# A change to a kernel

A Trainium2 kernel in raw Bass. Each change is traced through the code before it is run; then its result is given, and at the end why.

## The inputs

From the reference program:

~~~python
D_MODEL = 1024
BATCH = 1
SEQ = 512
DEPTH = 1
D_MIX = D_MODEL
ATT_WIDTH = D_MIX // 2
POOL_WIDTH = D_MIX - ATT_WIDTH
HEAD_DIM = 64
N_HEADS = ATT_WIDTH // HEAD_DIM
IDX_HEADS = 4
IDX_DIM = 64
IDX_ROPE_DIM = 32
INDEX_TOPK = 256
POOL_WINDOWS = (2, 4, 8, 16)
N_POOL_GROUPS = len(POOL_WINDOWS)
POOL_CH = POOL_WIDTH // N_POOL_GROUPS
D_FF = 2816
ROPE_THETA = 10000.0
NORM_EPS = 1e-6
Q_BLOCK = 128
IN_SPLITS = (ATT_WIDTH, ATT_WIDTH, ATT_WIDTH, IDX_HEADS * IDX_DIM, IDX_DIM, IDX_HEADS, POOL_WIDTH)
IN_COLS = sum(IN_SPLITS)
GRID_W = 64
CTX_LEN = 256
A_HEADS = 8
A_KV_HEADS = 2
A_GROUPS = A_HEADS // A_KV_HEADS
B_HEADS = 8
B_KV_HEADS = 2
B_GROUPS = B_HEADS // B_KV_HEADS
WINDOW = 128
BLOCK = 128
CONV_WIDTH = 3
LN_EPS = 1e-5
QK_EPS = 1e-6
N_MOD = 6
DEEPNORM_ALPHA = (2.0 * DEPTH) ** 0.25
DEEPNORM_BETA = (8.0 * DEPTH) ** -0.25
OFF_QA = 0
OFF_KA = OFF_QA + A_HEADS * HEAD_DIM
OFF_VA = OFF_KA + A_KV_HEADS * HEAD_DIM
OFF_QB = OFF_VA + A_KV_HEADS * HEAD_DIM
def setup_inputs(seed=0):
    out = dict(first_inputs(seed))
    for name, value in second_inputs(seed + 1).items():
        if name != "x":
            out[name + "_2"] = value
    return out
def setup_inputs(seed=0):
    import zlib
    import numpy as np
    out = dict(_drawn_inputs(seed))
    spreads = {}
    factors = {'ffn1_norm': 4.541,
     'mix_norm': 3.858,
     'q_norm': 8.0,
     'k_norm': 8.0,
     'ffn2_norm': 7.579,
     'ctx_2': 8.0,
     'c_ctx_2': 4.854,
     'b_mod_2': 6.121,
     'b_in_2': 8.0,
     'attn_sink_2': 8.0,
     'q_norm_g_2': 8.0,
     'k_norm_g_2': 8.0,
     'w_branch_a_2': 2.715,
     'w_branch_b_2': 3.194,
     'ln1_b_2': 2.873,
     'conv_b_2': 8.0,
     'ln2_b_2': 2.851}
    for name, (base, spread) in spreads.items():
        noise = np.random.default_rng([zlib.crc32(name.encode()), seed]).standard_normal(out[name].shape)
        drawn = base * np.exp(spread * noise) if base else spread * noise
        out[name] = jnp.asarray(drawn.astype(out[name].dtype))
    for name, factor in factors.items():
        out[name] = (out[name] * factor).astype(out[name].dtype)
    return out
~~~

## The kernel

This version passes the check below. Parts that the changes do not touch are left out, as marked.

~~~python
from contextlib import ExitStack
import numpy as np
import concourse.bass as bass
from concourse import mybir
F32 = mybir.dt.float32
F32R = mybir.dt.float32r
I32 = mybir.dt.int32
ALU = mybir.AluOpType
ACT = mybir.ActivationFunctionType
AX_X = mybir.AxisListType.X
P = 128
D = 1024
S = 512
KT = D // P
ST = S // P
FF = 2816
NF = FF // P
CTX = 256
CT = CTX // P
HS = S // 2
DH = 64
NH = 8
ATT = NH * DH
NKV = 2
IDX_HEADS, IDX_DIM, IDX_ROT = 4, 64, 32
IDX_COLS = IDX_HEADS * IDX_DIM + IDX_DIM + IDX_HEADS
TOPK = min(256, S // 4)
# ... lines 28 to 30 left out
RMS_EPS, QK_EPS, LN_EPS = 1e-6, 1e-6, 1e-5
# ... lines 32 to 62 left out
    before = np.where(col >= row, np.float32(0), neg)
    after = np.where(col <= row, np.float32(0), neg)
# ... lines 65 to 70 left out
        for where, half in parts:
# ... lines 72 to 84 left out
        self.engine, self.sem, self.n, self.links = engine, sem, 0, 0
    def link(self, instruction):
        instruction.then_inc(self.sem, 1)
        self.n, self.links = self.n + 1, self.links + 1
        self.engine.wait_ge(self.sem, self.n)
# ... lines 90 to 111 left out
def _build(nc, t, stack):
    stages = []
    def stage(name, slabs, width, sources):
        base = sum(s["slabs"] for s in stages)
# ... lines 116 to 130 left out
    def rows(name, w, first, width, per):
        stage(name, KT // per, per * width, lambda i, j: [
# ... lines 133 to 141 stand in the diff
    rows("v", w_in, 2 * ATT, ATT, 2)
    columns("out1", t["w_out"][0], 0, KT)
    ffn("f2", t["ffn2_w_gate"][0], t["ffn2_w_up"][0], 0, t["ffn2_w_down"][0])
    for g in range(3):
        rows(f"proj{g}", w_in2, 512 * g, 512, 2)
    columns("gates", w_in2, 1536, 16)
    wa, wb = t["w_branch_a_2"][0], t["w_branch_b_2"][0]
    lower, upper = slice(0, DH), slice(DH, P)
    def paired_heads(w, half):
        return w.rearrange("(v k p) n -> v p k n", v=2, p=DH)[half]
    stage("merge", KT, SLAB, lambda i, j: [
        (c, paired_heads(w, half)[:, :, bass.ds((i * 4 + j) * P, P)], rows)
        for c, w in ((0, wa), (4, wb)) for half, rows in enumerate((lower, upper))])
    columns("out2", t["w_out_2"][0], 0, KT)
    ffn("f3", t["w_up_2"][0], t["w_up_2"][0], FF, t["w_down_2"][0])
    stage_of = {s["name"]: s for s in stages}
    nxt = {a["name"]: b for a, b in zip(stages, stages[1:])}
    by_act = {"idx", "pool", "q", "k", "v", "gates"}
    drain_base, totals = {}, {"v": KT, "a": 0}
# ... lines 161 to 164 left out
    def sb(name, cols, dt=F32):
        return stack.enter_context(nc.sbuf_tensor(name, [P, cols], dt))
    first_byte = {}
    def region(name, cols):
        first_byte[name] = (nc.sbuf_base, cols * 4)
        return stack.enter_context(nc.sbuf_tensor(name + "_room", [P, cols], F32))
    def at(name, where, cols, dt=F32):
        room, first = where
        base, size = first_byte[room]
# ... lines 174 to 194 left out
    ones = sb("ones", P)
# ... lines 196 to 198 left out
    acc = at("acc", ("stats", S), S)
    sq = at("sq", ("stats", 2 * S), S)
    rn = sb("rn", ST)
    small = sb("small", 4 * 64)
# ... lines 203 to 206 left out
    gain2 = sb("gain2", 2 * DH)
    region("rope", 4 * ST * DH + 512)
    ropeT = at("ropeT", ("rope", 0), 4 * ST * DH)
    biasx = at("biasx", ("rope", 4 * ST * DH), 512)
    sink = sb("sink", 2 * NH)
# ... lines 212 to 215 left out
    vA = at("vA", ("kv", 3072), (CT + ST) * NKV * DH)
    vB = at("vB", ("kv", 3840), (CT + ST) * NKV * DH)
# ... lines 218 to 244 left out
    tA = at("tA", ("free", 0), S)
# ... lines 246 to 250 left out
    kctx = at("kctx", ("kv", 0), 4 * P)
    rel = at("rel", ("free", 12 * S + 9 * P), 2 * S)
    qiT = at("qiT", ("hid", 0), 4 * S)
    kiT = at("kiT", ("hid", 4 * S), S)
# ... lines 255 to 300 left out
    ps = stack.enter_context(nc.psum_tensor("ps", [P, 8, 512], F32))
    def sem(name):
        return stack.enter_context(nc.semaphore(name))
# ... lines 304 to 313 left out
    hi_ready = sem("hi_ready")
    lo_ready = sem("lo_ready")
    slab_done = sem("slab_done")
    drained_v, drained_a = sem("drained_v"), sem("drained_a")
# ... lines 318 to 322 left out
    act_ready = sem("act_ready")
# ... lines 324 to 326 left out
    row_sum, rn_ready, row_bcast = sem("row_sum"), sem("rn_ready"), sem("row_bcast")
# ... lines 328 to 331 left out
    mod_half, mod_sum, mod_cols = sem("mod_half"), sem("mod_sum"), sem("mod_cols")
    ctx_T, ctx_drained, hc_ready = sem("ctx_T"), sem("ctx_drained"), sem("hc_ready")
    kctx_ready = sem("kctx_ready")
    idx_rot, idx_T, idx_cols, idx_keys, idx_qk, idx_rel, idx_rel_used = (sem(n) for n in (
        "idx_rot", "idx_T", "idx_cols", "idx_keys", "idx_qk", "idx_rel", "idx_rel_used"))
    qi_zero = sem("qi_zero")
# ... lines 338 to 368 left out
    def units1():
        for tile in range(ST):
            for head in range(NH):
                w = P * (tile + 1)
                half = (slice(0, DH), slice(DH, P))[head % 2]
                yield dict(W=w, bank=head % 4,
                           product=(qT1[half, (tile % 2 * 4 + head // 2) * P:][:, 0:P],
# ... lines 376 to 446 left out
    def highs_to(what, n):
        return HIGHS.index((what, n)) + 1
    ACC_TOTAL = [KT, 2 * KT, 3 * KT, 5 * KT, 6 * KT]
    MOD_FIRST = {("f1", 2): 4, ("f2", 0): 7, ("f2", 1): 11}
    CTX_SUMS = {("f1_down0", 1, 0): 0, ("f1_up1", 0, 0): 1, ("f1_up1", 2, 0): 2, ("f1_down1", 0, 1): 3}
    ACT_BEFORE = {"f1": 0, "f2": 2 * KT, "f3": 5 * KT}
# ... lines 453 to 458 stand in the diff
    X_LAST = (6, 4, 5, 7)
    blocks_of = [u["W"] // P for u in group1]
    BY_ACT = blocks_of
    V_TURNS = [sum(nb > a for nb, a in zip(blocks_of[:n], BY_ACT)) for n in range(len(blocks_of) + 1)]
    TILE_TURN = {NH * q - 4: q for q in range(1, ST)}
    TURN1_BANK = ((1, 3), (5, 7), (5, 6), (5, 7))
# ... lines 465 to 471 stand in the diff
    vec_sources = [("ffn1_norm", t["ffn1_norm"][0]), ("mix_norm", t["mix_norm"][0]), ("ffn2_norm", t["ffn2_norm"][0]),
                   ("b_mod", t["b_mod_2"][0]), ("b_gate", t["b_in_2"][0, 1536:]), ("ln1_g", t["ln1_g_2"][0]),
# ... lines 474 to 480 left out
    flat = ps[:].rearrange("p b n -> p (b n)")
# ... lines 482 to 494 left out
    def result(buf, T):
        tiles = buf[:, T // ST * 4 * S:][:, 0:4 * S].rearrange("p (k s) -> p k s", s=S)
# ... lines 497 to 506 left out
    def bank(b, w=512, first=0):
        return ps[:, b, first:first + w]
# ... lines 509 to 527 left out
    def rotate(E, link, v, tmp, heads, groups, half, cos, sin, last=None):
# ... lines 529 to 544 left out
        else:
            ins.then_inc(last, 1)
# ... lines 547 to 558 left out
    def _(sp):
# ... lines 560 to 562 left out
        for half in range(2):
# ... lines 564 to 567 left out
        def slab(st, i, j, first=False):
# ... lines 569 to 581 left out
        def slabs(st, first, end):
            def body(i):
                for j in range(SLOTS):
                    slab(st, i, j)
            if st["name"] == "merge":
                for i in range(first, end):
                    body(i)
            else:
                loop(sp, first, end, body)
        for st in stages:
# ... lines 592 to 621 left out
    def _(pool):
# ... lines 623 to 629 left out
        def lows(st, i, then=None, slots=range(SLOTS), halves=(0, 1)):
# ... lines 631 to 639 left out
        link = chain.link
# ... lines 641 to 667 left out
        def zero_halves(buf, w, done):
            heads = buf[:].rearrange("p (a b s) -> p a b s", b=2, s=w)
            G.memset(heads[upper, :, 0, :], 0.0).then_inc(done, 1)
            G.memset(heads[lower, :, 1, :], 0.0).then_inc(done, 1)
# ... lines 672 to 702 left out
        for st in stages:
# ... lines 704 to 722 left out
            else:
                if st["name"] == "merge":
                    pool.wait_ge(q2_rot, 1)
                    pool.wait_ge(lo_ready, (st["base"]) * 2)
                    G.memset(kLA[four(0), :].bitcast(F32), DH ** 0.5).then_inc(low_zero, 1)
# ... lines 728 to 735 stand in the diff
                if st["name"] == "merge":
                    lows(st, 0, slots=(0, 1))
                    G.memset(kLB[lower, :].bitcast(F32), 0.0).then_inc(low_zero, 1)
# ... lines 739 to 741 left out
                    for kv in range(NKV):
                        sink_added(0, kv)
                    for T, e in STEPS2:
# ... lines 745 to 748 left out
                        for kv in range(NKV):
# ... lines 750 to 778 left out
    def _(pe):
        def product(out, a, b, first, last):
            return nc.tensor.matmul(out, a, b, start=first, stop=last)
        def split_product(out, wh, wl, xh, xl, first, last):
# ... lines 783 to 792 stand in the diff
            for q in range(ST):
                mm = product(bank(b, P, q * P), rn[:, q:q + 1].broadcast_to([P, P]), ident, True, True)
            mm.then_inc(row_bcast, 1)
        def feature_tiles(name, opH, opL, ready, K=KT, drained=drained_v, after=None, late=None, peel=0, during=None, tail=None,
                          first=None, paired=False):
            st = stage_of[name]
            def body(i, js=range(SLOTS)):
                for j in js:
                    pe.wait_ge(drained, i * 4 + (drain_base[name] + j - 3))
                    for k in range(K):
                        if k in (0, K // 2):
                            pe.wait_ge(lo_ready, i * 8 + ((st["base"] + j) * 2 + (1 if k == 0 else 2)))
# ... lines 805 to 813 left out
                    mm.then_inc(slab_done, 1)
# ... lines 815 to 831 left out
        def slab_pair(name, ready, K, after=None):
            st, d0 = stage_of[name], drain_base[name]
            for ks in (range(K - 1), (K - 1,)):
                for j in range(2):
                    for k in ks:
                        if k == 0:
                            pe.wait_ge(lo_ready, (st["base"] + j + 1) * 2)
# ... lines 839 to 844 left out
                        if k == K - 1:
                            mm.then_inc(slab_done, 1)
                            if after:
                                after(0, j)
        def token_tiles(name, width, bank0, before, after=None, tiles=None, inside=None, bank_free=None):
            st = stage_of[name]
            before()
            for j in range(SLOTS):
                for kk in range(2):
                    k, a = 2 * j + kk, j * SLAB + kk * width
                    pe.wait_ge(lo_ready, (st["base"] + j) * 2 + kk + 1)
                    if tiles is not None:
                        pe.wait_ge(act_ready, tiles + k + 1)
                    for q in range(ST):
                        if bank_free and k == 0:
                            pe.wait_ge(bank_free[0], bank_free[1] + q + 1)
                        xh, xl = (b[:, k * S + q * P:k * S + (q + 1) * P] for b in (actH, actL))
                        o = bank(bank0 + q, width)
                        product(o, xh, wH[:, a:a + width], k == 0, False)
                        product(o, xl, wH[:, a:a + width], False, False)
                        mm = product(o, xh, wL[:, a:a + width], False, k == KT - 1)
                        if name == "v" and k == KT - 1 and q < ST - 1:
                            mm.then_inc(v_block, 1)
                    if inside and kk == 0:
                        inside(j)
                mm.then_inc(slab_done, 1)
                if after:
                    after(j)
# ... lines 873 to 989 left out
        def third_slabs():
            st, d0 = stage_of["f3_up0"], drain_base["f3_up0"]
            for half in range(2):
                for js in ((0, 1, 2), (3,)):
                    for k in range(KT):
                        for j in js:
                            if half == 0 and k == 0:
                                pe.wait_ge(drained_v, d0 + j - 3)
                            if half == 0 and k in (0, KT // 2):
                                pe.wait_ge(lo_ready, (st["base"] + j) * 2 + (1 if k == 0 else 2))
# ... lines 1000 to 1005 left out
                            if half == 1 and k == KT - 1:
                                mm.then_inc(slab_done, 1)
# ... lines 1008 to 1043 left out
        def mod_sums(i, ctx_too):
            pe.wait_ge(mod_half, (i + 1) * 2)
            if not isinstance(i, int) or i > 0:
                pe.wait_ge(mod_cols, i)
# ... lines 1048 to 1050 left out
        def context_turn():
            pe.wait_ge(ctx_in, 16)
            pe.wait_ge(mod_cols, 4)
            pe.wait_ge(stat_out, 1)
            pe.wait_ge(cols_ready, 1)
            for k in range(KT):
                for q in range(CT):
# ... lines 1058 to 1060 left out
        def mod_hook(name, n):
            def sums(i):
                if (name, n) == ("f1", 2) and isinstance(i, int) and i == 0:
                    pe.wait_ge(ctx_drained, KT)
                if (name, n) == ("f2", 1) and not (isinstance(i, int) and i == 0):
                    return
# ... lines 1067 to 1078 stand in the diff
                for q in range(CT):
# ... lines 1080 to 1095 stand in the diff
                a = q * IDX_COLS
                for pair in range(2):
                    nc.tensor.transpose(bank(4 + pair, P, q * P), pi[:, a + pair * P:a + (pair + 1) * P], ident)
                mm = nc.tensor.transpose(ps[0:IDX_DIM, 6, q * P:(q + 1) * P], pi[:, a + 2 * P:a + 2 * P + IDX_DIM], ident)
            mm.then_inc(idx_T, 1)
        def idx_score(n):
            q, head = n // IDX_HEADS + 1, n % IDX_HEADS
            if n == 0:
                pe.wait_ge(stat_out, 2)
                pe.wait_ge(qi_zero, 2)
                pe.wait_ge(idx_cols, 4)
                pe.wait_ge(idx_keys, 2)
            if n >= 4:
                pe.wait_ge(idx_rel, n - 3)
# ... lines 1110 to 1115 stand in the diff
            for k in range(KT):
                a = j * SLAB + k * P
                mm = split_product(bank(j), wH[:, a:a + P], wL[:, a:a + P], actH[:, k * S:(k + 1) * S],
# ... lines 1119 to 1131 stand in the diff
            pe.wait_ge(drained_a, drain_base["k"] + 4)
            pe.wait_ge(k_scaled, 1)
        def pool_product(g):
# ... lines 1135 to 1142 left out
            product(bank(POOL_BANK[g]), pool_w[:, g * P:(g + 1) * P], u_pool[:, g * S:(g + 1) * S],
# ... lines 1144 to 1175 left out
        def first_turn(j):
            if j == 2:
                pe.wait_ge(drained_a, drain_base["q"] + 4)
# ... lines 1179 to 1183 left out
        def logit_pair(n):
# ... lines 1185 to 1188 left out
            for u in group1[n:n + 2]:
                q, keys = u["product"]
                product(bank(u["bank"], u["W"]), q, keys, True, True).then_inc(att_qk, 1)
        def turn(n):
            pe.wait_ge(probs, n + 1)
            if n == 0:
                pe.wait_ge(drained_a, drain_base["v"] + 2)
# ... lines 1196 to 1203 left out
        def first_attention():
            def values(n):
# ... lines 1206 to 1208 left out
                if n == 0:
                    pe.wait_ge(drained_a, drain_base["v"] + 4)
# ... lines 1211 to 1263 left out
        def turned_logits(T, e, kv):
            i, a = STEP_OF[T, e], kv * (CTX + S) + key_blocks(T)[e] * P
            kH, kL, rows = (kHB, kLB, slice(0, P)) if wide(T) else (kHA, kLA, slice(0, DH + 5))
# ... lines 1267 to 1413 left out
        for before in LAST_VALUES[last_step(TILES2 - 1) + 1]:
# ... lines 1415 to 1454 left out
    def _(act):
        chain = Chain(act, a_step)
        link = chain.link
# ... lines 1458 to 1476 left out
        def slabs(name, per, drain, finish=None, unroll=False, last=None):
            st = stage_of[name]
            def body(i, then, k):
                for j in range(SLOTS):
                    drain(i, j)
                    split(then, k, j)
                if finish:
                    finish(i)
            if unroll:
                for i in range(st["its"] - 1):
                    body(i, st, i + 1)
            else:
                chain.loop(0, st["its"] - 1, per, lambda i: body(i, st, i + 1))
            links = chain.links
            if last:
                last(st["its"] - 1)
            else:
                body(st["its"] - 1, nxt.get(name), 0)
            assert chain.links - links == per
        act.wait_ge(gain_T, 1)
        nc.scalar.activation(gain0[:], bank(1, KT), ACT.Copy).then_inc(gain_ready, 1)
        act.wait_ge(gain_ready, 1)
        def half_of_first_slab(half, landed):
            act.wait_ge(landed, 16)
            nc.scalar.activation(wH[:, half * 512:half * 512 + 512], raw[:, half * 512:half * 512 + 512],
                                 ACT.Copy).then_inc(hi_ready, 1)
        for k in range(KT):
            act.wait_ge(xT, k + 1)
            nc.scalar.activation(tile(actH, k), bank(X_BANK[k]), ACT.Copy, scale=gain0[:, k:k + 1]).then_inc(act_hi, 1)
# ... lines 1506 to 1518 left out
        for dst, src in ((gain1[:, 0:DH], t["q_norm"]), (gain1[:, DH:], t["k_norm"]),
# ... lines 1520 to 1522 left out
            act.dma_start(dst, src.broadcast_to([P, src.shape[1]])).then_inc(misc_in, 16)
# ... lines 1524 to 1529 left out
        def nothing(i, j):
# ... lines 1531 to 1534 left out
        def silu(name):
            def drain(i, j):
# ... lines 1537 to 1539 left out
                else:
                    f = i * 2 + j // 2
                    act.wait_ge(h_ready, f + (SILU_BEFORE[name] + 1))
                    nc.scalar.activation(tile(hidH, f), h[:], ACT.Copy).then_inc(h_high, 1)
            return drain
        def normed(name, gain, acc0):
            def drain(i, j):
                m = i * 4 + j
                act.wait_ge(drained_v, i * 4 + (drain_base[name] + j + 1))
                nc.scalar.activation(tile(actH, m), tile(x, m), ACT.Copy, scale=col(gain, m)).then_inc(act_hi, 1)
# ... lines 1550 to 1552 left out
        for n in range(len(PARTS)):
# ... lines 1554 to 1558 left out
            slabs(f"f1_up{n}", 0, silu(f"f1_up{n}"), next_chunk, unroll=n == 1)
            if n == 0:
                load_mod(0)
                slabs("f1_down0", 0, second_chunk)
# ... lines 1563 to 1569 stand in the diff
                split(nxt[name], 0, j)
            if first:
                first()
            if name != "v":
                act.wait_ge(slab_done, st["base"] + SLOTS)
            act.wait_ge(rn_ready, 2)
            if wait:
                act.wait_ge(*wait)
            for q in order:
                if name == "v":
                    act.wait_ge(v_block, q + 1)
                nc.scalar.activation(into[:, q * width:(q + 1) * width], bank(bank0 + q, width), ACT.Copy,
                                     scale=rn[:, q:q + 1]).then_inc(drained_a, ST // len(order))
            if not first:
                split(nxt[name], 0, SLOTS - 1)
        def head_squares(src, n, before):
            act.wait_ge(drained_a, drain_base[("q", "k")[n]] + 4)
            for q in range(ST):
                for head in range(NH):
                    a = head * DH
                    ins = nc.scalar.activation(rel[:, (q % 2) * S + a:][:, 0:DH], src[:, q * ATT + a:][:, 0:DH],
                                               ACT.Square, accum_out=ssq[:, n * 32 + q * NH + head:][:, 0:1])
# ... lines 1592 to 1597 stand in the diff
                act.wait_ge(idx_qk, n + 1)
# ... lines 1599 to 1615 stand in the diff
        head_squares(q1, 0, ST)
        def tile_columns(q):
            into = (qT1[:, q % 2 * 4 * P:][:, 0:4 * P].rearrange("p (a s) -> p a s", a=4),
                    kT1[:].rearrange("p (a s) -> p a s", a=4)[:, :, q * P:(q + 1) * P])
            for n, b in enumerate(TURN1_BANK[q]):
                act.wait_ge(qk_T, 2 * q + n + 1)
                nc.scalar.activation(into[n], bank(b).rearrange("p (a s) -> p a s", a=4), ACT.Copy).then_inc(qk_out, 1)
        def pool_high(g):
            act.wait_ge(pool_mm, g + 1)
            nc.scalar.activation(tile(hidH, 4 + g), bank(POOL_BANK[g]), ACT.Copy,
# ... lines 1626 to 1645 left out
        def first_attention():
            def copy(n):
# ... lines 1648 to 1651 left out
                nc.scalar.activation(probT1[:, (n % 2) * 768:][:, 0:w], bank(4, w), ACT.Copy).then_inc(probT_a, 1)
# ... lines 1653 to 1658 left out
        for k in range(4):
            act.wait_ge(at_T, k + 1)
            nc.scalar.activation(tile(hidH, k), bank(AT1_BANK[k]), ACT.Copy).then_inc(at_hi, 1)
# ... lines 1662 to 1674 left out
        def gate(i, j):
            act.wait_ge(slab_done, i * 4 + (stage_of["gates"]["base"] + j + 1))
            nc.scalar.activation(tile(gates, i * 4 + j), bank(j), ACT.Sigmoid,
                                 bias=col("b_gate", i * 4 + j)).then_inc(drained_a, 1)
        def turned_high(n, branch):
            act.wait_ge(q2_T, n + 1)
            src, high, _, copy = turned(n, branch)
            nc.scalar.activation(high, src, ACT.Copy).then_inc(q2_hi, 1)
            if copy is not None:
                nc.scalar.activation(copy, src, ACT.Copy).then_inc(k2_hi, 1)
        def last_gates(i):
# ... lines 1686 to 1689 left out
            act.wait_ge(lo_ready, merge["base"] * 2)
# ... lines 1691 to 1718 left out
        def queries_copied(T, kv):
            rows = upper if wide(T) else lower
# ... lines 1721 to 1832 left out
        def conv(name, n0):
            def drain(i, j):
                chan = i * 2 + (PARTS3[n0][0] + j // 2 + (NF if j % 2 else 0))
                buf = (cg, cu)[j % 2][:, (j // 2) * S:(j // 2 + 1) * S]
                act.wait_ge(slab_done, i * 4 + (stage_of[name]["base"] + j + 1))
# ... lines 1838 to 1897 left out
    def _(dve):
        chain = Chain(dve, v_step)
        link = chain.link
        V = nc.vector
        def rsqrt(out, v, w, last=None, room=None):
            a, y = small[:, 64:64 + w], out if room is None else room
            link(V.tensor_scalar(y.bitcast(I32), v.bitcast(I32), 1, None, ALU.logical_shift_right))
            link(V.tensor_scalar(y.bitcast(I32), y.bitcast(I32), -1.0, RSQRT_MAGIC, ALU.mult, ALU.add))
            for step in range(3):
                link(V.tensor_tensor(a, v, y, ALU.mult))
                link(V.scalar_tensor_tensor(a, a, -0.5, y, ALU.mult, ALU.mult))
                ins = V.scalar_tensor_tensor(out if step == 2 else y, a, 1.5, y, ALU.add, ALU.mult)
                if step == 2 and last is not None:
                    ins.then_inc(last[0], 1)
# ... lines 1912 to 1923 stand in the diff
            dve.wait_ge(stat_out, n + 1)
        def spread_scale(n):
            row_root(n)
            rows_spread(n)
        def add_term(term, count):
            V.tensor_tensor(acc[:], acc[:], term, ALU.add).then_inc(acc_done, 1)
# ... lines 1930 to 1933 left out
        def x_low(k):
            dve.wait_ge(act_hi, k + 1)
            V.scalar_tensor_tensor(tile(actL, k), bank(X_BANK[k]), gain0[:, k:k + 1], tile(actH, k).bitcast(F32),
                                   ALU.mult, ALU.subtract).then_inc(act_ready, 1)
# ... lines 1938 to 1952 left out
        V.tensor_tensor(small[:, 0:ST], ssq[:, 0:ST], ssq[:, ST:2 * ST], ALU.add).then_inc(acc_done, KT)
# ... lines 1954 to 1972 left out
        def mod_columns(chunk, ctx_too):
# ... lines 1974 to 1981 left out
            ins.then_inc(mod_cols, 1)
            dve.wait_ge(mod_cols, chunk + 1)
        def hidden(name, i, q, hid0):
            st, d0 = stage_of[name], drain_base[name]
            f = i * 2 + q
            dve.wait_ge(slab_done, i * 4 + (st["base"] + 2 * q + 1))
            V.tensor_tensor(g1[:], bank(2 * q), rB[:], ALU.mult).then_inc(drained_v, 1)
            dve.wait_ge(slab_done, i * 4 + (st["base"] + 2 * q + 2))
# ... lines 1990 to 1996 left out
        def add_down(name):
            st, d0 = stage_of[name], drain_base[name]
            def body(i, hook=None):
                for j in range(SLOTS):
# ... lines 2001 to 2003 left out
                    dve.wait_ge(slab_done, i * 4 + (st["base"] + j + 1))
# ... lines 2005 to 2020 left out
        def last_down(name, scale, gain, act0, hi0, sq0, acc0):
            st, d0 = stage_of[name], drain_base[name]
            link(V.memset(acc[:], 0.0))
            def body(i):
                for j in range(SLOTS):
                    m = i * 4 + j
                    dve.wait_ge(slab_done, i * 4 + (st["base"] + j + 1))
# ... lines 2028 to 2030 left out
                    V.scalar_tensor_tensor(tile(actL, m), tile(x, m), col(gain, m), tile(actH, m).bitcast(F32),
                                           ALU.mult, ALU.subtract).then_inc(act_ready, 1)
# ... lines 2033 to 2035 left out
            dve.wait_ge(act_ready, act0 + KT)
# ... lines 2037 to 2066 left out
        for n, (f0, nf) in enumerate(PARTS):
# ... lines 2068 to 2075 left out
                chain.loop(0, nf // 2, 0, lambda i, f0=f0: [hidden("f1_up0", i, q, f0) for q in range(2)])
            if n < 2:
# ... lines 2078 to 2105 stand in the diff
                c = ropeT[:, 2 * n * ST * DH:][:, 0:ST * DH].rearrange("p (q d) -> p q d", q=ST)
                s = ropeT[:, (2 * n + 1) * ST * DH:][:, 0:ST * DH].rearrange("p (q d) -> p q d", q=ST)
                link(V.tensor_tensor(c, cos.rearrange("p (q d) -> p q d", q=ST),
                                     g.unsqueeze(1).broadcast_to([P, ST, DH]), ALU.mult))
                for r in range(groups):
                    for to, frm in ((0, half), (half, 0)):
                        a = 2 * r * half
                        link(V.tensor_tensor(s[:, :, a + to:a + to + half],
                                             sin.rearrange("p (q d) -> p q d", q=ST)[:, :, a + to:a + to + half],
                                             g[:, a + frm:a + frm + half].unsqueeze(1).broadcast_to([P, ST, half]),
# ... lines 2116 to 2118 left out
        for q in range(ST):
            dve.wait_ge(drained_a, drain_base["idx"] + q + 1)
            v = pi[:, q * IDX_COLS:][:, 0:(IDX_HEADS + 1) * IDX_DIM].rearrange("p (h d) -> p h d", d=IDX_DIM)[:, :, 0:IDX_ROT]
            tmp = tA[:, 0:(IDX_HEADS + 1) * IDX_ROT].rearrange("p (h d) -> p h d", d=IDX_ROT)
            rotate(V, link, v, tmp, IDX_HEADS + 1, 1, IDX_ROT // 2, cv("cosi")[:, q * IDX_ROT:(q + 1) * IDX_ROT],
                 cv("sini")[:, q * IDX_ROT:(q + 1) * IDX_ROT], last=idx_rot)
# ... lines 2125 to 2130 stand in the diff
        for head in range(IDX_HEADS):
            half = (lower, upper)[head % 2]
            V.tensor_copy(qiT[half, head * S + P:(head + 1) * S], ps[half, 4 + head // 2, P:S]).then_inc(idx_cols, 1)
        def mask_of(q):
            return work[:, P * (q * (q + 1) // 2 - 1):][:, 0:P * (q + 1)]
        for n in range((ST - 1) * IDX_HEADS):
            q, head = n // IDX_HEADS + 1, n % IDX_HEADS
            w, m = P * (q + 1), mask_of(q)
            r, c = rel_room[n % 8][:, 0:w], pi[:, q * IDX_COLS + IDX_COLS - IDX_HEADS + head:][:, 0:1]
# ... lines 2140 to 2145 left out
            if head == IDX_HEADS - 1:
                link(V.tensor_tensor(m[:, q * P:], m[:, q * P:], cv("causal"), ALU.add))
        def pick(q, first=0, end=TOPK // 8):
            m, top = mask_of(q), small[:, 0:8]
            for _ in range(first, end):
                link(V.max(top, m))
                link(V.match_replace(m, top, m, TAKEN))
# ... lines 2153 to 2167 stand in the diff
        dve.wait_ge(drained_a, drain_base["q"] + 4)
# ... lines 2169 to 2175 stand in the diff
                                   tile(hidH, 4 + g).bitcast(F32), ALU.mult, ALU.subtract).then_inc(hid_ready, 1)
        def during1(n):
# ... lines 2178 to 2187 stand in the diff
        def masked(n, src):
            u, c = group1[n], n % 32
# ... lines 2190 to 2195 left out
        def first_attention():
# ... lines 2197 to 2206 left out
            def normalise(g):
# ... lines 2208 to 2212 left out
                V.tensor_tensor(u["out"].rearrange("p (h d) -> p h d", h=NH),
                                bank(6 + g % 2).rearrange("p (h d) -> p h d", h=NH),
                                inverse.unsqueeze(2).broadcast_to([P, NH, DH]), ALU.mult).then_inc(attn_out, 1)
# ... lines 2216 to 2226 left out
        def maximum(n):
            T, head = divmod(n, NH)
            at_col, pieces, mask = room_of(n)
            room = flat[:, at_col:at_col + sum(w for _, w in pieces)]
# ... lines 2231 to 2234 left out
            if wide(T):
                V.tensor_reduce(into, room, AX_X, ALU.max).then_inc(lg_max, 1)
# ... lines 2237 to 2239 left out
        def shift_spread(T, kv):
            rows, c = four(T), shift_col(T, kv)
# ... lines 2242 to 2244 left out
            V.tensor_tensor(four_heads(shifted_q[T % 2 * 2 + kv][rows, :]),
                            flat[0:5, c:c + P].unsqueeze(1).broadcast_to([5, 4, P]),
                            const[0:5, 1:5].unsqueeze(2).broadcast_to([5, 4, P]), ALU.mult).then_inc(shift_row, 1)
# ... lines 2248 to 2272 left out
        def second_attention():
            for T, e in STEPS2:
# ... lines 2275 to 2281 left out
                if e == 0 and wide(T - 1):
                    for kv in range(NKV):
# ... lines 2284 to 2291 left out
            for kv in range(NKV):
                last_add(TILES2 - 1, kv)
            normalise2(TILES2 - 1)
        first_attention()
# ... lines 2296 to 2301 stand in the diff
        for n, (f0, nf) in enumerate(PARTS):
            if n == 0:
# ... lines 2304 to 2317 left out
        st, d0 = stage_of["f2_down2"], drain_base["f2_down2"]
        def modulated(i):
            for j in range(SLOTS):
                m = i * 4 + j
                dve.wait_ge(slab_done, i * 4 + (st["base"] + j + 1))
# ... lines 2323 to 2327 left out
                V.tensor_tensor(tile(actL, m), h[:], tile(actH, m).bitcast(F32), ALU.subtract).then_inc(act_ready, 1)
                dve.wait_ge(act_ready, i * 4 + (3 * KT + j + 1))
# ... lines 2330 to 2343 left out
        for g in range(3):
            dve.wait_ge(slab_done, stage_of[f"proj{g}"]["base"] + SLOTS)
# ... lines 2346 to 2362 left out
        for q in range(ST):
# ... lines 2364 to 2366 left out
            for n, first, heads in ((0, 0, NH), (1, NH, NKV)):
                last = q2_rot if q == ST - 1 and n == 1 else None
# ... lines 2369 to 2415 left out
        base, acc0 = 3 * KT, ACC_TOTAL[2]
# ... lines 2417 to 2642 left out
        for half in range(2):
# ... lines 2644 to 2664 left out
~~~

## The check

Each version is built for the chip and then run in the instruction-level simulator with its race detector on. The run must end, and the outputs must be finite and agree with the reference within bounds. A version can fail by a data race, a semaphore race, a deadlock, NaN or inf, wrong values, a read of memory that it has not written, or a refusal by the build. The simulator fills memory that was never written with NaN and refuses most reads of bytes that still belong to an earlier tile.

## Change 1, to the kernel above

~~~diff
--- before.py
+++ after.py
@@ -133,9 +133,9 @@
             (0, kview(w)[:, j * per:(j + 1) * per, first:first + width])])
     w_in, w_in2 = t["w_in"][0], t["w_in_2"][0]
     ffn("f1", t["ffn1_w_gate"][0], t["ffn1_w_up"][0], 0, t["ffn1_w_down"][0])
+    rows("idx", w_in, 3 * ATT, IDX_COLS, 2)
     stage("ctxkv", 4, SLAB, lambda i, j: [(0, kview(w_in2)[:, 4 * (j % 2):4 * (j % 2) + 4,
                                                (512, 1280)[j // 2]:(512, 1280)[j // 2] + 256])])
-    rows("idx", w_in, 3 * ATT, IDX_COLS, 2)
     columns("pool", w_in, 3 * ATT + IDX_COLS, 4)
     rows("k", w_in, ATT, ATT, 2)
     rows("q", w_in, 0, ATT, 2)
@@ -453,6 +453,7 @@
     SILU_BEFORE = {f"f{a}_up{n}": NF * (a - 1) + f0 for a in (1, 2) for n, (f0, _) in enumerate(PARTS)}
     SQUARED = [(k, 0, S) for k in range(4)] + [(k, half * HS, HS) for half in range(2) for k in range(4, KT)]
     MISC_DMAS = 7
+    SCORES_FROM = 6
     DVE_LOWS = 0
     PROVISIONAL = 4.0 / 3.0
     X_BANK = (4, 5, 6, 7, 2, 3, 1, 4)
@@ -465,7 +466,7 @@
     POOL_AT = {1: 0, 6: 1, 9: 2, 14: 3}
     POOL_BANK = (5, 5, 5, 5)
     POOLED_BY = {4: 1, 12: 3, 20: 4}
-    PICK_AT = range(2, 22, 2)
+    PICK_AT = (5, 9, 13, 17)
     EARLY_TURN = {27: 0, 28: 1, 29: 2, 30: 3}
     AT1_BANK = (5, 6, 1, 2)
     GROUPS1 = len(group1) // NH
@@ -728,8 +729,8 @@
                     pool.wait_ge(low_zero, 1)
                     G.memset(kLA[DH:DH + 1, :].bitcast(F32), 0.0).then_inc(low_zero, 1)
                     pool.wait_ge(low_zero, 2)
-                if st["name"] == "idx":
-                    pool.wait_ge(slab_done, stage_of["ctxkv"]["base"])
+                if st["name"] == "ctxkv":
+                    pool.wait_ge(slab_done, stage_of["idx"]["base"])
                     pool.wait_ge(lo_ready, st["base"] * 2)
                     zero_halves(qiT, S, qi_zero)
                 begun = 0
@@ -783,10 +784,10 @@
             product(out, wh, xh, first, False)
             product(out, wh, xl, False, False)
             return product(out, wl, xh, False, last)
-        def row_sums(n):
+        def row_sums(n, b=4):
             pe.wait_ge(acc_done, ACC_TOTAL[n])
             for q in range(ST):
-                mm = product(ps[:, 4, q:q + 1], acc[:, q * P:(q + 1) * P], ones[:, 0:1], True, True)
+                mm = product(ps[:, b, q:q + 1], acc[:, q * P:(q + 1) * P], ones[:, 0:1], True, True)
             mm.then_inc(row_sum, 1)
         def spread_rows(n, b=5):
             pe.wait_ge(rn_ready, n + 1)
@@ -1067,12 +1068,16 @@
                 mod_sums(i + MOD_FIRST[name, n], False)
             return sums
         up_down("f1", 0, None)
+        def before_idx():
+            pe.wait_ge(mod_cols, 7)
+        def idx_sums(j):
+            if j == 2:
+                row_sums(1, 3)
+        token_tiles("idx", IDX_COLS, 4, before_idx, tiles=KT, inside=idx_sums)
         st = stage_of["ctxkv"]
         for j in range(SLOTS):
             pe.wait_ge(lo_ready, (st["base"] + j + 1) * 2)
             for kk in range(4):
-                if (j, kk) == (2, 2):
-                    row_sums(1)
                 k, a = 4 * (j % 2) + kk, j * SLAB + kk * 256
                 pe.wait_ge(hc_ready, k + 1)
                 at_k = (k % 4) * CTX
@@ -1080,16 +1085,13 @@
                     b = 2 * (j // 2) + q
                     if k == 0:
                         pe.wait_ge(drained_v, drain_base["ctxkv"] - 3 + b)
+                    if k == 0 and b == 3:
+                        pe.wait_ge(rn_ready, 2)
                     xh, xl = (c[k // 4][:, at_k + q * P:at_k + (q + 1) * P] for c in (hcH, hcL))
                     product(bank(b, 256), xh, wH[:, a:a + 256], k == 0, False)
                     product(bank(b, 256), xl, wH[:, a:a + 256], False, False)
                     mm = product(bank(b, 256), xh, wL[:, a:a + 256], False, k == KT - 1)
             mm.then_inc(slab_done, 1)
-        def before_idx():
-            pe.wait_ge(act_ready, 2 * KT)
-            pe.wait_ge(rn_ready, 2)
-            pe.wait_ge(mod_cols, 7)
-        token_tiles("idx", IDX_COLS, 4, before_idx)
         def idx_turns():
             pe.wait_ge(idx_rot, ST)
             for q in range(ST):
@@ -1110,6 +1112,10 @@
             product(bank(4 + n % 4, P * (q + 1)), qiT[:, head * S + q * P:][:, 0:P], kiT[:, 0:P * (q + 1)],
                     True, True).then_inc(idx_qk, 1)
         st = stage_of["pool"]
+        pe.wait_ge(drained_a, drain_base["idx"] + 4)
+        pe.wait_ge(rn_ready, 2)
+        spread_rows(1, 7)
+        idx_turns()
         for j in range(SLOTS):
             pe.wait_ge(lo_ready, (st["base"] + j + 1) * 2)
             pe.wait_ge(drained_v, drain_base["ctxkv"] + j + 1)
@@ -1119,13 +1125,8 @@
                                    actL[:, k * S:(k + 1) * S], k == 0, k == KT - 1)
                 if k == KT - 1:
                     mm.then_inc(slab_done, 1)
-                if j * KT + k >= 2 * KT + 4:
-                    idx_score(j * KT + k - (2 * KT + 4))
-            if j == 0:
-                pe.wait_ge(drained_a, drain_base["idx"] + 4)
-                spread_rows(1, 7)
-            if j == 1:
-                idx_turns()
+                if 0 <= j * KT + k - SCORES_FROM < (ST - 1) * IDX_HEADS:
+                    idx_score(j * KT + k - SCORES_FROM)
         token_tiles("k", ATT, 4, lambda: None, bank_free=(idx_rel, 8))
         token_tiles("q", ATT, 0, lambda: pe.wait_ge(drained_a, drain_base["pool"] + 4))
         def before_v():
@@ -1563,7 +1564,6 @@
                 load_mod(2)
             else:
                 slabs(f"f1_down{n}", 0, nothing if n < 2 else normed("f1_down2", "mix_norm", ACC_TOTAL[0]))
-        slabs("ctxkv", 0, nothing)
         def token_stage(name, bank0, into, width, wait=None, first=None, order=range(ST)):
             st = stage_of[name]
             for j in range(SLOTS - 1):
@@ -1592,6 +1592,7 @@
                 ins.then_inc(qk_sq, 1)
                 act.wait_ge(qk_sq, before + q + 1)
         token_stage("idx", 4, pi, IDX_COLS)
+        slabs("ctxkv", 0, nothing)
         def relus(first, end):
             for n in range(first, end):
                 w = P * (n // IDX_HEADS + 2)
@@ -1599,17 +1600,14 @@
                 if n >= 8:
                     act.wait_ge(idx_rel_used, n - 7)
                 nc.scalar.activation(rel_room[n % 8][:, 0:w], bank(4 + n % 4, w), ACT.Relu).then_inc(idx_rel, 1)
+        act.wait_ge(idx_T, 1)
+        for half in (lower, upper):
+            nc.scalar.activation(kiT[half, :], ps[0:DH, 6, :], ACT.Copy).then_inc(idx_keys, 1)
         for j in range(SLOTS):
-            if j == 3:
-                relus(4, 12)
+            relus(*(min(max(KT * n - SCORES_FROM, 0), (ST - 1) * IDX_HEADS) for n in (j, j + 1)))
             act.wait_ge(slab_done, stage_of["pool"]["base"] + j + 1)
             nc.scalar.activation(tile(u_pool, j), bank(j), ACT.Copy).then_inc(drained_a, 1)
             split(stage_of["k"], 0, j)
-            if j == 1:
-                act.wait_ge(idx_T, 1)
-                for half in (lower, upper):
-                    nc.scalar.activation(kiT[half, :], ps[0:DH, 6, :], ACT.Copy).then_inc(idx_keys, 1)
-                relus(0, 4)
         token_stage("k", 4, k1, ATT, wait=(idx_rel_used, 12))
         head_squares(k1, 1, 0)
         token_stage("q", 0, q1, ATT)
@@ -1912,12 +1910,12 @@
                     dve.wait_ge(*last)
                 else:
                     link(ins)
-        def row_scale(n, eps):
+        def row_scale(n, eps, b=4):
             dve.wait_ge(row_sum, n)
-            link(V.tensor_scalar(small[:, 0:ST], bank(4, ST), eps, None, ALU.add))
-            row_root(n)
-        def row_root(n):
-            rsqrt(rn[:], small[:, 0:ST], ST, last=(rn_ready, n + 1), room=bank(4, ST, 64) if n else None)
+            link(V.tensor_scalar(small[:, 0:ST], bank(b, ST), eps, None, ALU.add))
+            row_root(n, b)
+        def row_root(n, b=4):
+            rsqrt(rn[:], small[:, 0:ST], ST, last=(rn_ready, n + 1), room=bank(b, ST, 64) if n else None)
         def rows_spread(n, b=5):
             dve.wait_ge(row_bcast, n + 1)
             V.tensor_copy(rB[:], bank(b)).then_inc(stat_out, 1)
@@ -2078,28 +2076,8 @@
                 add_down(f"f1_down{n}")
             else:
                 last_down("f1_down2", 0.5, "mix_norm", KT, KT, KT, ACC_TOTAL[0])
-        row_scale(1, RMS_EPS)
+        row_scale(1, RMS_EPS, 3)
         dve.wait_ge(misc_in, MISC_DMAS * 16)
-        kc = kctx[:].rearrange("p (q v b d) -> p q v b d", q=CT, v=NKV, b=2)
-        for g, v in ((0, vA), (1, vB)):
-            dve.wait_ge(slab_done, stage_of["ctxkv"]["base"] + 2 * g + 2)
-            for q in range(CT):
-                b = 2 * g + q
-                link(V.tensor_tensor(kc[:, q, :, g, :], bank(b, P).rearrange("p (v d) -> p v d", d=DH),
-                                     biasx[:, g * 256:g * 256 + P].rearrange("p (v d) -> p v d", d=DH), ALU.add))
-                V.tensor_tensor(v[:, q * P:(q + 1) * P], bank(b, P, P), biasx[:, g * 256 + P:g * 256 + 256],
-                                ALU.add).then_inc(drained_v, 1)
-        dve.wait_ge(drained_v, drain_base["ctxkv"] + 4)
-        kb = kctx[:].rearrange("p (n b d) -> p n b d", b=2, d=DH)[:, :, 1, :]
-        tk = tA[:, 0:2 * P].rearrange("p (n d) -> p n d", d=DH)
-        link(V.tensor_tensor(tk, kb, kb, ALU.mult))
-        link(V.tensor_reduce(small[:, 0:4], tk, AX_X, ALU.add))
-        link(V.tensor_scalar(small[:, 0:4], small[:, 0:4], 1.0 / DH, QK_EPS, ALU.mult, ALU.add))
-        rsqrt(small[:, 128:132], small[:, 0:4], 4)
-        link(V.tensor_tensor(kb, kb, small[:, 128:132].unsqueeze(2).broadcast_to([P, 4, DH]), ALU.mult))
-        V.tensor_tensor(kb, kb, gain2[:, DH:].unsqueeze(1).broadcast_to([P, 4, DH]), ALU.mult).then_inc(kctx_ready, 2)
-        dve.wait_ge(kctx_ready, 2)
-        link(V.tensor_scalar(sink[:, NH:], sink[:, 0:NH], -1.0, None, ALU.mult))
         def gained_tables(cos, sin, gain, groups, half):
             for n in range(2):
                 g = gain[:, n * DH:(n + 1) * DH]
@@ -2125,6 +2103,15 @@
             dve.wait_ge(idx_rot, q + 1)
         wi = pi[:].rearrange("p (q c) -> p q c", q=ST)[:, :, IDX_COLS - IDX_HEADS:]
         link(V.tensor_scalar(wi, wi, IDX_SCALE, None, ALU.mult))
+        kc = kctx[:].rearrange("p (q v b d) -> p q v b d", q=CT, v=NKV, b=2)
+        for g, v in ((0, vA), (1, vB)):
+            dve.wait_ge(slab_done, stage_of["ctxkv"]["base"] + 2 * g + 2)
+            for q in range(CT):
+                b = 2 * g + q
+                link(V.tensor_tensor(kc[:, q, :, g, :], bank(b, P).rearrange("p (v d) -> p v d", d=DH),
+                                     biasx[:, g * 256:g * 256 + P].rearrange("p (v d) -> p v d", d=DH), ALU.add))
+                V.tensor_tensor(v[:, q * P:(q + 1) * P], bank(b, P, P), biasx[:, g * 256 + P:g * 256 + 256],
+                                ALU.add).then_inc(drained_v, 1)
         rows_spread(1, 7)
         dve.wait_ge(idx_T, 1)
         dve.wait_ge(qi_zero, 2)
@@ -2153,15 +2140,15 @@
             if end == TOPK // 8:
                 link(V.tensor_scalar(m, m, TAKEN / 1.5, NEG, ALU.is_gt, ALU.mult))
         pick(1)
-        pick(2, 0, 11)
+        pick(2)
+        pick(3, 0, 2)
         def head_scales(n, before, out, last):
             dve.wait_ge(qk_sq, before + ST)
             link(V.tensor_scalar(small[:, 0:32], ssq[:, n * 32:n * 32 + 32], 1.0 / DH, RMS_EPS, ALU.mult, ALU.add))
             rsqrt(out, small[:, 0:32], 32, last=last, room=bank((0, 4)[n], 32))
         dve.wait_ge(drained_a, drain_base["k"] + 4)
         head_scales(1, 0, k_scale[:], (k_scaled, 1))
-        pick(2, 11)
-        pick(3, 0, 2)
+        pick(3, 2, 8)
         for q in range(2):
             dve.wait_ge(qk_sq, ST + q + 1)
             rotated(V, link, q1, 0, q, tA)
@@ -2169,7 +2156,7 @@
         head_scales(0, ST, q_scale, (q_scaled, 1))
         for q in range(2):
             times_scale(V, q1, q_scale, q).then_inc(qk_rot, 1)
-        pick(3, 2, 5)
+        pick(3, 8, 11)
         def pool_low(g):
             dve.wait_ge(pool_hi, g + 1)
             V.scalar_tensor_tensor(tile(hidL, 4 + g), bank(POOL_BANK[g]), col("pool_scale", g),
@@ -2178,10 +2165,10 @@
             if n - 2 in POOL_AT:
                 pool_low(POOL_AT[n - 2])
             if n in PICK_AT:
-                pick(3, 6 + PICK_AT.index(n), 7 + PICK_AT.index(n))
+                pick(3, 12 + PICK_AT.index(n), 13 + PICK_AT.index(n))
         def rest_of_v(n):
             if n == 1:
-                pick(3, 5, 6)
+                pick(3, 11, 12)
                 for q, (done, count) in ((1, (v_block, 2)), (3, (slab_done, stage_of["v"]["base"] + SLOTS))):
                     dve.wait_ge(done, count)
                     V.tensor_scalar(tile(v1, q), bank(4 + q), rn[:, q:q + 1], None, ALU.mult).then_inc(v_late, 1)
@@ -2296,6 +2283,17 @@
         for k in range(4):
             dve.wait_ge(at_hi, k + 1)
             V.tensor_tensor(tile(hidL, k), bank(AT1_BANK[k]), tile(hidH, k).bitcast(F32), ALU.subtract).then_inc(hid_ready, 1)
+        dve.wait_ge(drained_v, drain_base["ctxkv"] + 4)
+        kb = kctx[:].rearrange("p (n b d) -> p n b d", b=2, d=DH)[:, :, 1, :]
+        tk = tA[:, 0:2 * P].rearrange("p (n d) -> p n d", d=DH)
+        link(V.tensor_tensor(tk, kb, kb, ALU.mult))
+        link(V.tensor_reduce(small[:, 0:4], tk, AX_X, ALU.add))
+        link(V.tensor_scalar(small[:, 0:4], small[:, 0:4], 1.0 / DH, QK_EPS, ALU.mult, ALU.add))
+        rsqrt(small[:, 128:132], small[:, 0:4], 4)
+        link(V.tensor_tensor(kb, kb, small[:, 128:132].unsqueeze(2).broadcast_to([P, 4, DH]), ALU.mult))
+        V.tensor_tensor(kb, kb, gain2[:, DH:].unsqueeze(1).broadcast_to([P, 4, DH]), ALU.mult).then_inc(kctx_ready, 2)
+        dve.wait_ge(kctx_ready, 2)
+        link(V.tensor_scalar(sink[:, NH:], sink[:, 0:NH], -1.0, None, ALU.mult))
         last_down("out1", 1.0, "ffn2_norm", 2 * KT, 2 * KT, 2 * KT, ACC_TOTAL[1])
         row_scale(2, RMS_EPS)
         rows_spread(2)
~~~

### Trace

1. Hunks in order.
   - The `idx` stage moves ahead of `ctxkv`, so bases, `nxt` and slab order change.
   - `SCORES_FROM = 6` is new. `PICK_AT` becomes four turns.
   - Pool zeroes `qiT` at the start of `ctxkv`.
   - `row_sums` takes a bank.
   - On PE, `idx` runs first, with row sums into bank 3 inside it. `ctxkv` follows with an extra `rn_ready` wait, then `spread_rows(1, 7)`, `idx_turns` and pool, with scores from step 6.
   - On ACT, `slabs("ctxkv")` moves after the idx drain, the `kiT` copies move before the pool loop, and the relus are re-split.
   - On DVE, `row_scale` takes a bank, the context K/V drain moves after the idx rotation, key normalisation and the `sink` negation move after `at_hi`, and the `pick` ranges change.

2. Do the weight slabs still chain? `f1_down2` splits `nxt`, now `idx`. `token_stage("idx")` calls `split(nxt[name], 0, j)` for slabs 0 to 2 of `ctxkv`, and slab 3 after its drains. `slabs("ctxkv", 0, nothing)` then splits the four slabs of `pool`, and the pool loop splits `k`. Each stage is split once, in the new order. `idx` is in `by_act` and `ctxkv` is not, so swapping them leaves the order of increments inside each drain counter alone.

3. What guards the early idx products? `act_ready >= 2 * KT` is gone, but `tiles=KT` gives `act_ready >= 8 + k + 1` before k: 9 at k=0, 16 at k=7. `x_low` supplied the first eight and `last_down` supplies one per tile, after that tile's `actH`, which it reads. `rn_ready` 2 guarded bank 4, where the old row sums lived. They now use bank 3, so banks 4 to 7 need only `mod_cols` 7, which stays.

4. Bank 3. `inside` is called once per j, at kk=0, so `row_sums(1, 3)` runs once, at j=2. It waits for `acc_done` 16, which follows the squares of the last `f1_down2` tile. Its accumulation group shares no bank with the open idx groups, so the clearing of written bits that the Trainium skill's PSUM page describes for a whole bank and quadrant does not touch them. DVE reads `bank(3, ST)` after `row_sum` 1 and keeps rsqrt scratch at column 64 of bank 3. Its last instruction raises `rn_ready` to 2. PE first writes bank 3 for the context at j=2, q=1, k=0, where b = 2*1+1 = 3, exactly where `if k == 0 and b == 3` waits. The collision is closed.

5. Is there a cycle among PE, ACT and DVE? PE idx needs `acc_done` only. ACT drains idx after `rn_ready` 2, which DVE gives in `row_scale(1, RMS_EPS, 3)` without waiting on idx. PE ctxkv needs splits of its slabs: three come in the idx loop and the fourth after the drains. DVE rotates after `drained_a`, then waits on ctxkv `slab_done` +2 and +4; PE reaches those without needing the rotation. PE then waits for `idx_rot` 4, given before the context drain. DVE `rows_spread` needs `row_bcast` 2, issued after ctxkv. No cycle appears.

6. Bank reuse after that. Banks 4 to 6 take transposes and bank 7 the broadcast, after `drained_a` idx+4 emptied all four. Pool bank j waits for `drained_v` ctxkv+j+1; DVE increments in the order b = 0, 1, 2, 3. Score 0 needs `stat_out` 2, `idx_cols` 4 and `idx_keys` 2, so banks 7, 4, 5 and 6 are all read out first.

7. Scores and relus, with KT=8. Score n falls at step n+6: score 0 at step 6, score 2 at step 8, score 11 at step 17. ACT ranges are j=0: (0, 2); j=1: (2, 10); j=2: (10, 12); j=3: (12, 12). That is twelve, none repeated. Before slab 0 ends PE issues scores 0 and 1, without any relu wait. Score 4 at step 10 needs `idx_rel` 1, available from j=0. Score 6 at step 12 needs 3, and relu 2 needs score 2 at step 8. Relu 8 needs `idx_rel_used` 1, from DVE. PE slab 1 needs pool slab 1, split before the loop. `k` still waits for `idx_rel` 9 to 12 on banks 4 to 7. No deadlock.

8. Are `idx_keys` early enough? ACT now copies bank 6 before its pool loop, after `idx_T`, which PE raises before pool. `kiT` lies in `hid`; `f1_down2`, its last reader there, precedes idx on PE. `qiT` zeroing waits for `slab_done` at the idx base, meaning all of `f1_down2`, as strong as the old wait for that stage.

9. Picks. TOPK = min(256, 128) = 128, so 16 rounds. For tile 3 the ranges are 0–2, 2–8, 8–11, 11–12, then turns 5, 9, 13, 17 give 12 to 16. The last has `end == 16` and writes the final mask at turn 17; tile 3 begins at unit 24. The order is monotone because `rest_of_v(1)` precedes turn 5. `pick(2)` is now whole, before any unit. Wrong values are ruled out here.

10. Key normalisation after `at_hi`. `kctx` and both V buffers were already live across first attention, so nothing overwrites them there. `drained_v` ctxkv+4 covers DVE's own unlinked writes. `tA` and `small` are reused after all four `at_hi`, hence after attention output was transposed; the operations are linked. `gain2` is preloaded. Could an engine wait for `kctx_ready` 2 before that point and stall attention? The waiting lines are left out; the name serves the second branch, and a wait before the attention output would be needed for a cycle. No printed line shows one.

11. Does the later ctxkv read something overwritten early? `hcH` and `hcL` are now read while ACT writes `pi` and DVE writes `tA` and `ropeT`. Previously DVE had waited for ctxkv before those. The placements of `hcH`, `hcL` and `pi` are left out. `ropeT` and `biasx` are disjoint by their offsets, 0 and 4·ST·DH, so the delayed bias read is sound.

12. Weighing. Counts, bank guards and pick rounds all close. The riskiest new access is the bank 3 write by the context product, closed by `if k == 0 and b == 3` with `pe.wait_ge(rn_ready, 2)`. What remains is the unseen placement of the context tiles and the unseen `kctx_ready` consumer; the printed lines show no failure. The forecast is a pass.

Verdict before the run: it passes the check (chance of passing: 72 in 100).

### Result

The version passed the check. It also gave the right result on a Trainium2 chip.

## Why change 1 passed

A near version failed with a data race:

~~~text
RaceCondition: Serialization hazard (Pool instruction with Q7 core 4 writing SBUF partitions 64-79 then Pool instruction with Q7 core 0 writing SBUF partitions 64-79): the earlier instruction is Pool instruction #161 and engine Pool is only synchronized with Pool instructions through #153 when the current instruction issues; two Q7 cores both reading, or both writing, the same 16 SBUF partitions at the same time can corrupt data and hang the Pool engine (seen on trn2 hardware). Make the Pool engine wait for the earlier instruction's completion before it issues the current one.
Earlier instruction:
[cut]
~~~

From that version to this one:

~~~diff
--- before.py
+++ after.py
@@ -467,5 +467,5 @@
     POOL_BANK = (5, 5, 5, 5)
     POOLED_BY = {4: 1, 12: 3, 20: 4}
-    PICK_AT = range(2, 22, 2)
+    PICK_AT = (5, 9, 13, 17)
     EARLY_TURN = {27: 0, 28: 1, 29: 2, 30: 3}
     AT1_BANK = (5, 6, 1, 2)
@@ -732,4 +732,5 @@
                 if st["name"] == "ctxkv":
                     pool.wait_ge(slab_done, stage_of["idx"]["base"])
+                    pool.wait_ge(lo_ready, st["base"] * 2)
                     zero_halves(qiT, S, qi_zero)
                 begun = 0
@@ -2140,5 +2141,6 @@
                 link(V.tensor_scalar(m, m, TAKEN / 1.5, NEG, ALU.is_gt, ALU.mult))
         pick(1)
-        pick(2, 0, 11)
+        pick(2)
+        pick(3, 0, 2)
         def head_scales(n, before, out, last):
             dve.wait_ge(qk_sq, before + ST)
@@ -2147,6 +2149,5 @@
         dve.wait_ge(drained_a, drain_base["k"] + 4)
         head_scales(1, 0, k_scale[:], (k_scaled, 1))
-        pick(2, 11)
-        pick(3, 0, 2)
+        pick(3, 2, 8)
         for q in range(2):
             dve.wait_ge(qk_sq, ST + q + 1)
@@ -2156,5 +2157,5 @@
         for q in range(2):
             times_scale(V, q1, q_scale, q).then_inc(qk_rot, 1)
-        pick(3, 2, 5)
+        pick(3, 8, 11)
         def pool_low(g):
             dve.wait_ge(pool_hi, g + 1)
@@ -2165,8 +2166,8 @@
                 pool_low(POOL_AT[n - 2])
             if n in PICK_AT:
-                pick(3, 6 + PICK_AT.index(n), 7 + PICK_AT.index(n))
+                pick(3, 12 + PICK_AT.index(n), 13 + PICK_AT.index(n))
         def rest_of_v(n):
             if n == 1:
-                pick(3, 5, 6)
+                pick(3, 11, 12)
                 for q, (done, count) in ((1, (v_block, 2)), (3, (slab_done, stage_of["v"]["base"] + SLOTS))):
                     dve.wait_ge(done, count)
~~~

The easiest place to break was Pool's zeroing of `qiT` at the start of `ctxkv`. `zero_halves` writes `heads[upper, :, 0, :]`, whose operand starts at partition 64, then `heads[lower, :, 1, :]`, starting at 0. Pool's Q7 cores count from the operand's start partition, so partitions 64–79 belong to core 0 in the first memset and to core 4 in a full-height instruction. The GPSIMD page states that consecutive Pool instructions are no barrier between cores.

`pool.wait_ge(lo_ready, st["base"] * 2)` keeps it right: Pool first waits until two low-half increments per slab of all earlier stages have arrived, `idx` included.

The near version lacked that line. Its message names core 4 writing partitions 64–79 and then core 0 writing the same, with Pool synchronised through #153 against an earlier #161. The earlier instruction is likely a low-half write of an idx slab and the later one likely the upper memset; the message's listing is cut. The remaining wait, `slab_done` at the idx base, covers only stages before `idx`. The other hunks only redistribute DVE's `pick` rounds, and the message concerns Pool alone. The passing kernel before the change held the same `lo_ready` wait, under `idx`.

The trace in hindsight. The forecast was right, but no step examined the Pool memset against the Pool low-half writes before it; step 8 treats the zeroing only as to `slab_done`, and step 12 ranks bank 3 as riskiest. Steps 3 and 4 do close the PSUM bank guards, and step 7's split (0, 2), (2, 10), (10, 12), (12, 12) recounts correctly.

Step 9 is right at "TOPK = min(256, 128) = 128": `S // 4` is 128, and 128 // 8 = 16 rounds also holds; recounted, the ranges reach 16. Step 5 is false as worded at "PE idx needs `acc_done` only": `token_tiles` also waits for `lo_ready`, `act_ready` and, through `before_idx`, `mod_cols` 7. DVE's `row_scale` likewise waits for `row_sum` 1, which PE raises inside idx. Its conclusion that no cycle appears still stands. Steps 10 to 12 left `kctx_ready` consumers and the `hcH`, `hcL` placement open; the pass settles both for the simulator, and the correct chip run agrees.

To carry over. When a Pool memset on the upper half of the partitions is moved to follow full-height Pool writes, check that Pool waits for those writes' completion, since an operand starting at partition 64 gives its partitions to different Q7 cores.
